# A change to a kernel

A Trainium2 kernel in raw Bass. Each change is traced through the code before it is run; then its result is given, and at the end why.

## The inputs

From the reference program:

~~~python
D_MODEL = 1024
BATCH = 1
SEQ = 256
DEPTH = 2
FOX_HEADS = 4
FOX_HEAD_DIM = 64
MOBA_HEADS = 4
MOBA_HEAD_DIM = 64
MOBA_BLOCK = 256
MOBA_TOPK = 3
MOBA_Q_CHUNK = 32
MLA_HEADS = 8
MLA_NOPE_DIM = 64
MLA_ROPE_DIM = 32
MLA_V_DIM = 64
MLA_Q_RANK = 256
MLA_KV_RANK = 128
ROPE_THETA = 10000.0
T5_BUCKETS = 32
T5_MAX_DISTANCE = 128
Q_BLOCK = 128
D_FF = -(-8 * D_MODEL // (3 * 256)) * 256
RMS_EPS = 1e-6
FOX_W = FOX_HEADS * FOX_HEAD_DIM
MOBA_W = MOBA_HEADS * MOBA_HEAD_DIM
MLA_W = MLA_HEADS * MLA_V_DIM
MIX_WIDTH = FOX_W + MOBA_W + MLA_W
IN_SIZES = (FOX_W, FOX_W, FOX_W, FOX_HEADS, MOBA_W, MOBA_W, MOBA_W, MLA_Q_RANK, MLA_KV_RANK, MLA_ROPE_DIM)
IN_WIDTH = 3 * FOX_W + FOX_HEADS + 3 * MOBA_W + MLA_Q_RANK + MLA_KV_RANK + MLA_ROPE_DIM
DEPTH_2 = 4
CHUNK = 64
N_MIXERS = 3
NORM_EPS = 1e-6
N_SUBLAYER_NORMS = 6
HG_EXPAND = 128
HG_HEADS = D_MODEL // HG_EXPAND
HG_F_DIM = HG_HEADS * HG_EXPAND
HG_V_DIM = D_MODEL // HG_HEADS
HG_BLOCK = 16
HG_MID = HG_BLOCK // 2
def setup_inputs(seed=0):
    out = dict(first_inputs(seed))
    for name, value in second_inputs(seed + 1).items():
        if name != "x":
            out[name + "_2"] = value
    return out
def setup_inputs(seed=0):
    import zlib
    import numpy as np
    out = dict(_drawn_inputs(seed))
    spreads = {}
    factors = {}
    for name, (base, spread) in spreads.items():
        noise = np.random.default_rng([zlib.crc32(name.encode()), seed]).standard_normal(out[name].shape)
        drawn = base * np.exp(spread * noise) if base else spread * noise
        out[name] = __import__('jax').numpy.asarray(drawn.astype(out[name].dtype))
    for name, factor in factors.items():
        out[name] = (out[name] * factor).astype(out[name].dtype)
    return out
~~~

## The kernel

This version passes the check below. Parts that the changes do not touch are left out, as marked.

~~~python
from contextlib import ExitStack, contextmanager
import numpy as np
import concourse.bass as bass
from concourse import mybir
F32 = mybir.dt.float32
F32R = mybir.dt.float32r
U32 = mybir.dt.uint32
ALU = mybir.AluOpType
ACT = mybir.ActivationFunctionType
AXX = mybir.AxisListType.X
P = 128
S = 256
NT = S // P
D = 1024
KD = D // P
# ... lines 16 to 27 left out
ROPE = 32
MLA_QK = HD + ROPE
MLA_H = 8
HB = 16
NHB = P // HB
ADA_W = 2 * D
# ... lines 34 to 56 left out
def constants():
# ... lines 58 to 66 left out
    half = ROPE // 2
    inv = (f(1.0) / (f(10000.0) ** (np.arange(half, dtype=f) / f(half)))).astype(f)
    ang = np.arange(S, dtype=f)[:, None] * inv[None]
    for n, fn in (("cos", np.cos), ("sin", np.sin)):
        c[n] = fn(ang).astype(f).reshape(NT, P, half).transpose(1, 0, 2).reshape(P, -1)
# ... lines 72 to 91 left out
class Steps:
# ... lines 93 to 108 left out
    def at(self, name, back=0):
        if name not in self.table:
            return 1
        sem, value, where = self.table[name]
        mine = {i: reg for i, reg, _ in self.loops}
        for i in where:
            if i not in mine:
                value += (self.trips[i] - 1) * self.per.get((i, sem.name), 0)
        if back:
            value -= back * self.per.get((self.loops[-1][0], sem.name), 0)
        for i in where:
            if i in mine:
                value = mine[i] * self.per.get((i, sem.name), 0) + value
        return value
    def units(self, value, which, ring=None):
        for i, reg, units in self.loops:
            value = reg * (16 * units[which] // ring if ring else units[which]) + value
# ... lines 126 to 132 left out
        before, r, n = dict(self.count), self.r, self.n
# ... lines 134 to 143 left out
def program(nc, A, out, table, per, trips):
    ctx = ExitStack()
    with ctx:
        def sb(name, shape, dt=F32):
            return ctx.enter_context(nc.sbuf_tensor(name, shape, dt))
# ... lines 149 to 160 left out
        ones = sb("ones", [P, P])
# ... lines 162 to 167 left out
        at = [0]
        def m(shape):
            n = int(np.prod(shape))
            v = M[:, at[0]:at[0] + n]
            at[0] += n
            assert at[0] <= M.shape[1], at[0]
            names = "abcd"[:len(shape)]
            if len(shape) == 1:
                return v
            return v.rearrange(f"p ({' '.join(names)}) -> p {' '.join(names)}", **dict(zip(names[1:], shape[1:])))
# ... lines 178 to 181 left out
        Bt = ctx.enter_context(nc.psum_tensor("B", [P, 4, 512], F32))
        B = [Bt[:, i, :] for i in range(4)]
# ... lines 184 to 210 left out
        vector_step, gpsimd_step = sem("vector_step"), sem("gpsimd_step")
# ... lines 212 to 221 left out
        early_summed, tables_loaded, forget_loaded = sem("early_summed"), sem("tables_loaded"), sem("forget_loaded")
# ... lines 223 to 232 left out
        acc = m([ADA_W])
# ... lines 234 to 258 left out
        at[0] = 0
        scan_mask = m([2 * S]); intra = m([4 * P]); cross = m([4 * P // 2]); tile_mask = m([4 * (NHB + 1)])
        hv, hg = m([NT, D]), m([NT, D])
        hq, hf, hk, hl = (m([2, S]) for _ in range(4))
        hb = hf
        osq, hd = (tmp[:, i * 512:i * 512 + 512].rearrange("p (a b) -> p a b", a=2) for i in range(2))
        hstat = m([16])
        q_r, k_r, q_i, k_s = ([m([2, S]) for _ in range(2)] for _ in range(4))
        e_b = m([2, S])
        ends, sums = m([4, NHB + 1]), m([4, NHB + 1])
        gaps, falls = m([4, NHB * NHB]), m([4, NHB * NHB])
        start_fall = m([2, NHB])
        q_x = [m([2, P]) for _ in range(2)]
        far_keys, far_queries, key_end = m([4, P]), m([4, P]), m([2, P])
        ksT, S0, atm = m([2, P]), m([2, P]), m([4, P])
        hgrn_row = m([S])
        ho = xn
        at[0] = 0
        dbias = m([DIFF_H, S])
        cdist = m([S])
        dq, dk = m([DIFF_H, S]), m([DIFF_H, S])
        dv = m([NT, D])
        dss, dp = m([4, S]), m([4, S])
        dt1, dw = m([2, S]), m([2, S])
        dpT = m([3, P])
        dstat = m([4, 32])
        o_hi = [a_both[0][:, 0:2]] + [h_hi[:, 2 * u:2 * u + 2] for u in range(1, 4)]
        o_lo = [a_both[1][:, 0:2]] + [h_lo[:, 2 * u:2 * u + 2] for u in range(1, 4)]
        lamrow = m([4, HD])
        lam2 = m([16])
        diff_row = m([S])
        do = xn
        at[0] = 0
        band = m([4, S + P])
        pu = m([4, NT, CH])
        def pooled_parts(g):
            if g == POOL_ORDER[0]:
                return a_both[0][:, 0:2], a_both[1][:, 0:2]
            return h_hi[:, 2 * g:2 * g + 2], h_lo[:, 2 * g:2 * g + 2]
        rows_c, ident_c = tmp[:, 0:P], tmp[:, P:P + 8]
# ... lines 299 to 306 stand in the diff
            return w[r0:r0 + k * P, :].rearrange("(k p) n -> p k n", p=P)
        hgrn_units = [(g * D + c * CH) for c in range(4) for g in ((1, 0, 2, 3) if c else (2, 3, 1, 0))]
        def gains(p):
            if p[0] in "MF":
                a, b = {"M": (C_MIXA, C_MIXB), "F": (C_FFNA, C_FFNB)}[p[0]]
                return (lambda k: col[:, a + k:a + k + 1]), (lambda k: col[:, b + k:b + k + 1])
            c = C_SUB + (3 * int(p[0]) + "amb".index(p[1])) * KD
            return (lambda k: col[:, c + k:c + k + 1]), None
        def hgrn_bank(t, g):
            return 2 * t if g else 4 + 2 * t
        names = [f"{i}{c}" for i in range(4) for c in "amb"]
        input_of = dict(zip(names, ["F1"] + names))
        next_of = {p: n for n, p in input_of.items()}
        following = dict(zip(["M0", "F0", "M1", "F1"] + names[:-1], ["F0", "M1", "F1"] + names))
        def paired(p):
            return p[0] == "F" or p[1] in "ab" or p in ("0m", "3m")
        def folded(p):
            return p is not None and p[0] not in "MF" and p[1] in "ab"
        def turned_bank(p, t, k):
            if part_of(p) == 2:
                b = ((0, 1) if p in ("0m", "2m", "3m") else (2, 3)) + (4 + 2 * t, 5 + 2 * t)
                return B[b[k // 2]][:, (k % 2) * P:(k % 2) * P + P]
            return B[4 + 2 * t + k // 4][:, (k % 4) * P:(k % 4) * P + P]
        def part_of(p):
            return 2 if unscaled(p) or modulated(p) else 4
        def modulated(p):
            return p in ("F0", "M1", "F1")
        def wide(p, tag):
            return folded(p) and tag in ("second", "loop")
        def unscaled(p):
            return folded(p) or p in UNSCALED_MIXERS
        inverse_row = xn[:, 0, 0:S]
        inverse_diagonal = xn[:, 1, 0:S]
        gate_scaled = xn[:, 0, 2 * S:4 * S]
        low_part = xn[:, 1, 2 * S:4 * S]
        GATE_BANKS, UP_BANKS = (3, 0), (1, 2)
        diff_values, diff_turned = (3, 7, 3, 3), (3, 7, 0, 1)
        def diff_scores(j, g):
            return B[(4 if j < 12 else 0) + g][:, 0:S]
# ... lines 346 to 349 left out
            for other, jobs in jobs_of(p).items():
                if other == place:
                    return before + i
                before += len(jobs)
        def chunks_of(p):
            return [f"c{c}" for c in range(2, NCH - 1)] if jobs_of(p) else ["loop"]
        def tiles_of(v, t):
            return v[:, t * P:t * P + (t + 1) * P]
        def group_banks(kind):
            return {"fox": (5,), "mla": (0, 1), "moba": (2,)}[kind]
        @block.sync
        def _(sp):
            st = steps(sp, output_stored)
            def load(src, k=KD):
                slot = st.r % RING
                sp.wait_ge(unit_split, st.units(st.r + 1, 0))
                st.apart()
                n = src.shape[-1]
                sp.dma_start(shape3(raw[slot][:, 0:k * n], k) if k > 1 else raw[slot][:, 0:n], src)\
                    .then_inc(unit_loaded[slot], 16)
                st.r += 1
                st.n += 1
            def pair_of_blocks(p, w, parts, which):
                for half in range(2):
                    src = wrows(w, half * D // 2, KD // 2).rearrange("p k (m n) -> p k m n", m=parts)
                    slot = st.r % RING
                    dst = raw[slot][:, 0:KD * CH].rearrange("p (k two n) -> p k two n", k=KD // 2, two=2)
                    sp.wait_ge(unit_split, st.units(st.r + 1, 0))
                    sp.dma_start(dst[:, :, 0], src[:, :, which, 0:CH]).then_inc(pair_loaded[half], st.step(f"{p}.pair{half}", pair_loaded[half], 16))
                    sp.dma_start(dst[:, :, 1], src[:, :, which + 1, 0:CH]).then_inc(unit_loaded[slot], 16)
                    st.r += 1
                    st.n += 1
            def pair_of_columns(w, c, n):
                for half in range(2):
                    load(wrows(w, half * D // 2, KD // 2)[:, :, c:c + n], KD // 2)
            def ada_unit(l, third, k):
                load(A["w_ada"][l][k * P:k * P + P, third * ADA_W:third * ADA_W + ADA_W], 1)
                st.n -= 1
            def scale_unit(i):
# ... lines 389 to 395 stand in the diff
                def jobs(place):
                    for n, (what, i) in enumerate(jobs_of(p).get(place, ()), job_number(p, place, 0) or 0):
                        slot = n % RING
                        if n >= RING:
                            sp.wait_ge(job_summed, n - RING + 1)
                        if n == 0 or p == "F1":
                            sp.wait_ge(vector_step, st.at(f"M{p[1]}.x1"))
                        if what in ("gate", "scale"):
                            layer, c = (int(p[1]), 2 * ADA_W + D) if what == "gate" else (1, 2 * ADA_W)
                            src = A["w_ada"][layer][2 * i * P:2 * i * P + 2 * P, c:c + D].rearrange("(k p) n -> p k n", p=P)
                            sp.dma_start(shape3(job_raw[slot], 2), src).then_inc(job_loaded[slot], 16)
                        else:
                            src = A["w_ada"][1][i * P:i * P + P, what * ADA_W:what * ADA_W + ADA_W]
                            sp.dma_start(job_raw[slot], src).then_inc(job_loaded[slot], 16)
                def gate(i):
                    load(wgu[:, bass.ds(i * CH, CH)].rearrange("(k p) n -> p k n", p=P))
                def up(i):
                    load(wgu[:, bass.ds(i * CH + FF, CH)].rearrange("(k p) n -> p k n", p=P))
                def down(i):
                    load(wdn[bass.ds(i * CH, CH), :].rearrange("(k p) n -> p k n", p=P), 2)
                pair_of_blocks(p, wgu, 2, 0)
                gate(1)
                up(1)
                down(0)
                if jobs_of(p):
                    for c in range(1, NCH - 1):
                        jobs(f"E{c}")
                        gate(c + 1)
                        jobs(f"A{c}")
                        up(c + 1)
                        down(c)
                    jobs(f"E{NCH - 1}")
                else:
                    with st.loop(p, NCH - 3, STEP_UNITS) as j:
                        gate(j + 2)
                        up(j + 2)
                        down(j + 1)
                    gate(NCH - 1)
                    up(NCH - 1)
# ... lines 435 to 439 left out
            def early_unit(k):
                i = k - EARLY_DIRECT
                sp.dma_start(early_raw[i], A["w_ada"][0][k * P:k * P + P, 0:ADA_W]).then_inc(early_loaded[i], 16)
# ... lines 443 to 446 left out
            for t in range(NT):
                sp.dma_start(x[:, t, :], A["x"][0, t * P:t * P + P, :]).then_inc(x_loaded, st.step("x.loaded", x_loaded, 16))
            for k in EARLY_SUMMED:
                early_unit(k)
            for l in range(LAYERS):
# ... lines 452 to 456 left out
                for e in MIX_LOADS[l]:
# ... lines 458 to 466 left out
                    if l == 0 and e == "v_f":
                        for dst, src in ((tri.rearrange("p a b -> p (a b)"), A["K_tri"]), (cs[:, 0].rearrange("p a b -> p (a b)"), A["K_cos"]),
                                         (cs[:, 1].rearrange("p a b -> p (a b)"), A["K_sin"]), (causal, A["K_causal"])):
                            sp.dma_start(dst, src).then_inc(tables_loaded, st.step("tables", tables_loaded, 16))
# ... lines 471 to 495 left out
            for t in range(NT):
                sp.wait_ge(vector_step, st.at(f"3b.x{t}"))
                sp.dma_start(out[0, t * P:t * P + P, :], x[:, t, :]).then_inc(output_stored, st.step(f"out{t}", output_stored, 16))
            sp.wait_ge(output_stored, st.at("out1"))
        @block.tensor
        def _(pe):
# ... lines 502 to 509 left out
            def unit(rounded=False, half=None):
                if half:
                    pe.wait_ge(scalar_step, st.at(f"{half}.lead.rounded"))
# ... lines 513 to 520 left out
            def stationary(o, name, ready=None, kt=KD, halfway=None):
                hi, lo = unit()
                for c in range(2):
                    if halfway and c:
                        halfway()
                    for k in range(kt):
                        if ready and c == 0 and k % 4 == 0:
                            pe.wait_ge(vector_step, st.at(f"{ready}.h{NT - 1}.{k // 4}"))
                        s = slice(k * CH + c * P, k * CH + c * P + P)
# ... lines 530 to 532 left out
            def stationary_wide(banks, name, halfway=None):
                hi, lo = unit()
                for c in range(2):
                    if halfway and c:
                        halfway()
                    for k in range(KD):
                        s = slice(k * CH + c * P, k * CH + c * P + P)
# ... lines 540 to 542 left out
            def rounded_first(o, name, halfway=None):
                split = st.units(st.r + 1 + RING, 0)
                hi, lo = unit(True)
                part = lambda k, c: slice(k * CH + c * P, k * CH + c * P + P)
# ... lines 547 to 557 left out
            def moving(os, name, n, lh, ll, kt, stride, halfway=None, by=lambda v: v):
                hi, lo = unit()
                for t in range(NT):
                    if halfway and t:
                        halfway()
                    for c, (o, w) in enumerate(os[t]):
                        for k in range(kt):
                            s = slice(k * stride + c * 512, k * stride + c * 512 + w)
# ... lines 566 to 573 left out
            def into_y_tile(t, hi, lo, lh, ll, first, last, follower=None, halfway=None):
                for k in range(2):
                    if halfway and k:
                        halfway()
                    for c in range(2):
                        if follower and k == 1:
                            turned_input(follower, 0, c)
                        s = slice(k * D + c * 512, k * D + c * 512 + 512)
# ... lines 582 to 603 left out
            def idle_products(n, bank):
                for _ in range(n):
                    pe.matmul(bank[:, 0:P], ident[:, :], ones[:, :], start=True, stop=True)
# ... lines 607 to 617 left out
            def first_pair_folded(p, banks, names):
                units = [unit(), unit(half=p)]
                rounded, split = st.units(st.n, 1), st.units(st.r + RING, 0)
                first, second = (by_tokens(w, half, banks) for half, w in enumerate(units))
# ... lines 622 to 627 left out
                pe.wait_ge(vector_step, st.at(f"{p}.lead.half"))
# ... lines 629 to 644 left out
            def first_pair(p, banks, names, n=2 * CH):
                if modulated(p):
# ... lines 647 to 649 left out
                    if p == "M1":
                        pe.wait_ge(job_summed, st.at("M1.acc_scale"))
                        sum_columns("M1.cols_scale", acc_scale, B[banks[1]])
                    else:
                        idle_products(6, spare)
# ... lines 655 to 660 left out
                    idle_products(5, spare)
# ... lines 662 to 665 left out
                else:
                    units = [unit(True)]
                    split = st.units(st.r + RING, 0)
                    pe.wait_ge(vector_step, st.at(f"{p}.lead.half"))
# ... lines 670 to 678 left out
            def next_columns(p):
                if p == "F0":
                    pe.wait_ge(vector_step, st.at("F0.post"))
                    pe.wait_ge(job_summed, st.at("M1.acc0"))
                    sum_columns("M1.cols0", acc_next, B[3])
                    return
                if p == "M0":
                    pe.wait_ge(st.sem_of("M0.acc1"), st.at("M0.acc1"))
                    sum_rows("M0.rows1", acc[:, 0:D], (0, 1))
                pe.wait_ge(vector_step, st.at(f"{p}.ob3"))
                sum_columns(f"{p}.cols1", acc[:, D:2 * D], B[3])
            def by_tokens(w, half, banks, n=2 * CH):
                hi, lo = w
                def work(t, ready, part=None, ks=range(KD // 2)):
                    out = B[banks[t]][:, 0:n]
                    for i in ks:
                        k = half * KD // 2 + i
                        if ready and k % part_of(ready) == 0:
                            pe.wait_ge(vector_step, st.at(f"{ready}.h{t}.{k // part_of(ready)}"))
                        s = slice(i * n, i * n + n)
# ... lines 699 to 708 left out
            def stationary_half(o, w, c, name=None):
                hi, lo = w
                for k in range(KD):
                    s = slice(k * CH + c * P, k * CH + c * P + P)
# ... lines 713 to 715 left out
            def moving_half(o, w, t, name=None):
                hi, lo = w
                for k in range(KD):
                    s = slice(k * CH, k * CH + CH)
# ... lines 720 to 780 left out
            def mixer1(l):
# ... lines 782 to 786 left out
                def at(e):
                    st.r = first + MIX_LOADS[l].index(e)
# ... lines 789 to 801 left out
                if l == 0:
                    idle_products(4, B[7])
# ... lines 804 to 823 left out
                def scores(j):
# ... lines 825 to 837 left out
                    for t in range(NT):
                        o, qs, w = tiles_of(B[j % 2], t), slice(t * P, t * P + P), (t + 1) * P
# ... lines 840 to 890 left out
                def dense(s):
# ... lines 892 to 914 left out
                    elif s == 11:
# ... lines 916 to 918 left out
                        if l:
                            pe.wait_ge(st.sem_of(f"{p}.acc1"), st.at(f"{p}.acc1"))
                            sum_rows(f"{p}.rows1", acc[:, 0:D], (6, 7))
# ... lines 922 to 925 left out
                for s in range(19):
# ... lines 927 to 929 left out
                    if s == 17 and l == 0:
                        pe.wait_ge(vector_step, st.at("M0.acc2"))
                        sum_columns("M0.cols2", tmp, B[7])
                    elif s == 17:
                        pe.wait_ge(vector_step, st.at(f"{p}.m14"))
                        idle_products(6, B[0])
# ... lines 936 to 961 left out
            def sum_columns(name, src, o, by=ones[:, :], which=None):
                for k in range(src.shape[1] // P) if which is None else which:
                    mm = pe.matmul(o[:, k:k + P], src[:, k * P:k * P + P], by, start=True, stop=True)
                mm.then_inc(tensor_step, st.step(name))
            def hgrn(p):
# ... lines 967 to 976 left out
                def near_scores(c):
# ... lines 978 to 983 left out
                    for h in range(2):
                        for t in range(NT):
                            ts = slice(t * P, t * P + P)
# ... lines 987 to 996 left out
                def far_scores(c):
# ... lines 998 to 1002 left out
                    for i in range(4):
                        h, t = divmod(i, NT)
                        half = slice(i * P // 2, i * P // 2 + P // 2)
                        late = q_i[c % 2][:, h, t * P:t * P + P].rearrange("p (b two j) -> p b two j", two=2, j=HB)[:, :, 1, :]
                        pe.matmul(B[bo][:, half].rearrange("p (b j) -> p b j", j=HB), k_s[c % 2][:, h, t * P:t * P + P], late,
# ... lines 1008 to 1083 left out
            def diff(p):
                units = {}
                def half(e, c):
# ... lines 1087 to 1094 left out
                def scores(j):
# ... lines 1096 to 1102 left out
                    for g in range(2):
                        part = slice(g * HD, g * HD + HD)
# ... lines 1105 to 1155 left out
                half("k0", 0)
                half("k0", 1)
# ... lines 1158 to 1160 left out
                for s in range(19):
                    for e in dense.get(s, ()):
                        half(e[0:2], "ab".index(e[2]))
# ... lines 1164 to 1175 left out
                    if s == 16:
                        pe.wait_ge(vector_step, st.at(f"{p}.m15"))
                        idle_products(7, B[0])
# ... lines 1179 to 1185 left out
            def pooling(p):
# ... lines 1187 to 1198 left out
                pe.wait_ge(scalar_step, st.at(f"{p}.p{second}.ev"))
                for g in (first, second, third):
                    banded(g)
                tokens(fourth)
                hi, lo = unit()
                for g in POOL_ORDER:
                    if g == second:
                        banded(fourth)
                    pe.wait_ge(vector_step, st.at(f"{p}.pt{g}"))
                    for c in range(2):
                        for k in range(2):
                            s = slice((2 * g + k) * CH + c * P, (2 * g + k) * CH + c * P + P)
                            parts = pooled_parts(g)
                            mm = mm3(B[g][:, c * S:c * S + S], hi[:, s], lo[:, s], tokens_of(parts[0][:, k]), tokens_of(parts[1][:, k]), k == 0, k == 1)
                    if g != POOL_ORDER[-1]:
                        mm.then_inc(tensor_step, st.step(f"{p}o.tr{g}"))
                g = POOL_ORDER[-1]
                mm.then_inc(unit_multiplied, st.step(f"{p}o.tr{g}", unit_multiplied))
                for n in (0, 2):
                    pair = POOL_ORDER[n:n + 2]
                    into_y_pair(p, [f"{p}.out{v}" for v in pair],
                                [(h_hi[:, 2 * v:2 * v + 2], h_lo[:, 2 * v:2 * v + 2]) for v in pair], n == 0, n == 2,
                                lambda t, i: None if t else pe.wait_ge(vector_step, st.at(f"{p}o.h{pair[i]}")))
            def bias_rows():
                pe.wait_ge(gpsimd_step, st.at("t5.lhs"))
                pe.wait_ge(t5_loaded, st.at("t5.loaded"))
                for h in range(4):
                    mm = pe.matmul(B[h][:, 0:T5_W], t5_lhs[0:33, h * P:h * P + P], bucket[0:33, :],
                                   start=True, stop=True)
                mm.then_inc(tensor_step, st.step("t5.rows"))
            def columns(name, n, b, src):
                pe.wait_ge(st.sem_of(f"{name}.loaded"), st.at(f"{name}.loaded"))
                st.apart()
                pe.transpose(B[b][:, 0:n], src[0:n, :], ident[0:n, 0:n]).then_inc(tensor_step, st.step(f"{name}.T"))
            pe.wait_ge(c_loaded, st.at("c.loaded"))
            pe.transpose(B[4][:, 0:8], rows_c[0:8, :], ident_c[0:8, 0:8]).then_inc(tensor_step, st.step("c.T"))
            pe.wait_ge(scalar_step, st.at("c.col"))
            pe.wait_ge(early_loaded[0], 16)
# ... lines 1237 to 1256 stand in the diff
                    columns("L1", 27, 2, rows)
                elif c == 2:
                    columns("V", 96, 3, rows_v)
                    pe.wait_ge(scalar_step, st.at("L1.col"))
                    columns("W", 43, 2, rows_w)
                elif c == 4:
                    pe.wait_ge(scalar_step, st.at("W.col"))
                    pe.wait_ge(job_summed, st.at("F0.acc2"))
                    sum_rows("F0.rows2", acc[:, D:2 * D], (2, 3))
            def gate_of_last(c):
                if c == 6:
                    pe.wait_ge(job_summed, st.at("F1.acc2"))
                    sum_rows("F1.rows2", acc[:, D:2 * D], (2, 3))
            mixer1(0)
            ffn("F0", between_chunks)
            mixer1(1)
            ffn("F1", gate_of_last)
            pe.wait_ge(vector_step, st.at("F1.post"))
            for i in range(4):
                ffn(f"{i}a")
                (hgrn, diff, pooling)[i % 3](f"{i}m")
                ffn(f"{i}b")
        @block.scalar
        def _(act):
            st = steps(act, scalar_step)
            def hi(n):
                act.wait_ge(unit_loaded[st.r % RING], st.units(16 * (st.r // RING + 1), 0, RING))
                act.wait_ge(unit_multiplied, st.units(st.n + 1, 1))
                act.activation(w_hi[st.n % RING][:, 0:n], raw[st.r % RING][:, 0:n], ACT.Copy).then_inc(unit_rounded, 1)
                st.r += 1
                st.n += 1
            def hi_lead(p, n):
                if paired(following[p]):
                    act.wait_ge(pair_loaded[0], st.at(f"{following[p]}.pair0"))
                hi(n)
            def wait_pair(p):
                if paired(p):
                    act.wait_ge(pair_loaded[1], st.at(f"{p}.pair1"))
            def hi_half(p, n, half):
                if half == 0:
# ... lines 1297 to 1299 left out
                s = slice(half * n // 2, half * n // 2 + n // 2)
                i = act.activation(w_hi[st.n % RING][:, s], raw[st.r % RING][:, s], ACT.Copy)
                if half == 0:
# ... lines 1303 to 1309 left out
            def square(name, i, src):
                st.apart()
                act.drain()
                act.activation(junk[:, 0:src.shape[-1]], src, ACT.Square, accum_out=stat[:, 0, i:i + 1]).then_inc(scalar_step, st.step(name))
# ... lines 1314 to 1386 left out
            def ffn(p, lead, after=lambda c: None):
                def move_low(p, tag, which, banks):
                    for c in range(2):
                        mm = copy(low_part[:, c * S:c * S + S], B[banks[c]][:, S:2 * S])
                    mm.then_inc(scalar_step, st.step(f"{p}.{tag}.{which}_low"))
# ... lines 1392 to 1681 left out
            def diff(p):
# ... lines 1683 to 1691 left out
                def move_turned(j):
# ... lines 1693 to 1696 left out
                    s = slice(t * P, (2 * t + 1) * P)
# ... lines 1698 to 1749 left out
            def pooling(p):
                def first_values(u, which):
                    act.wait_ge(unit_multiplied, st.at(f"{p}.p{second}"))
                    for t, b in enumerate((first, second)):
                        mm = act.activation(pu[:, u, t], which(B[b]), ACT.Identity, scale=stat[:, 2, t:t + 1])
# ... lines 1755 to 1844 left out
        def _(dve):
# ... lines 1846 to 1851 left out
            def lo_first(p, n):
# ... lines 1853 to 1856 left out
                lo_part(0, n // 2).then_inc(vector_step, st.step(f"{p}.lead.half"))
# ... lines 1858 to 1883 left out
            def boundary(done, p, n=0, factor=1.0, lead=0):
                def post_norm(t):
# ... lines 1886 to 1889 left out
                    for c in range(2):
                        s = slice(c * 512, c * 512 + 512)
# ... lines 1892 to 1897 left out
                def post_norm_halves(t):
# ... lines 1899 to 1902 left out
                    for g in range(2):
                        s = slice(g * 512, g * 512 + 512)
# ... lines 1905 to 1908 left out
                    for g in range(2):
                        s = slice(g * 512, g * 512 + 512)
# ... lines 1911 to 1966 left out
            def ffn(p, lead, after=lambda c: None):
                def jobs(place):
                    for n, (what, i) in enumerate(jobs_of(p).get(place, ()), job_number(p, place, 0) or 0):
# ... lines 1970 to 1973 left out
                        if what in ("gate", "scale"):
                            o, tag = (acc[:, D:2 * D], f"{p}.even{i}") if what == "gate" else (acc_scale, f"M1.scale_even{i}")
# ... lines 1976 to 1984 left out
                        else:
                            o = acc if what else acc_next
                            if i == 0:
                                dve.wait_ge(bias_loaded, st.at("M1.bias1" if what else "M1.bias_scale"))
                            dve.scalar_tensor_tensor(o, v, col[:, C_C + i:C_C + i + 1], o, ALU.mult, ALU.add)\
                                .then_inc(job_summed, st.step(f"M1.acc{what}", job_summed))
                def join(tag, which, banks):
                    dve.wait_ge(scalar_step, st.at(f"{p}.{tag}.{which}_low"))
                    for c in range(2):
                        s = slice(c * S, c * S + S)
                        i = tt(gate_scaled[:, s], B[banks[c]][:, 0:S], low_part[:, s], ALU.add)
                    i.then_inc(vector_step, st.step(f"{p}.{tag}.{which}_joined"))
                    dve.wait_ge(vector_step, st.at(f"{p}.{tag}.{which}_joined"))
# ... lines 1998 to 2050 left out
                dve.wait_ge(unit_multiplied, st.at(f"{p}.last.up"))
                tt(halves(tmp[:, 2 * S:4 * S]), shuffled(tmp[:, 0:2 * S]), shuffled(B[1]), ALU.mult)\
                    .then_inc(vector_step, st.step(f"{p}.last.mul"))
                dve.wait_ge(scalar_step, st.at(f"{p}.last.ahi"))
                tt(last_rows[1], tmp[:, 2 * S:4 * S], last_rows[0].bitcast(F32), ALU.subtract)\
                    .then_inc(vector_step, st.step(f"{p}.last.act"))
                if lead:
                    lo(lead)
            def lead_out():
                for _ in range(3):
                    lo(2 * D)
            def rest_out():
                lo(2 * D)
                lo(LEAD)
            LEAD, MIX_LEAD = KD * CH, KD // 2 * LATENTS
            def mac(p, third, k, o):
                if k == 0:
                    dve.wait_ge(bias_loaded, st.at(f"{p}.bias{third}"))
                dve.wait_ge(unit_loaded[st.r % RING], st.units(16 * (st.r // RING + 1), 0, RING))
                dve.wait_ge(unit_split, st.units(st.r + RING, 0))
                dve.scalar_tensor_tensor(o, raw[st.r % RING][:, 0:ADA_W], col[:, C_C + k:C_C + k + 1], o,
                                                 ALU.mult, ALU.add).then_inc(unit_split, st.step(f"{p}.acc{third}", unit_split))
                st.r += 1
            def first_mac(k):
                dve.wait_ge(unit_loaded[st.r % RING], st.units(16 * (st.r // RING + 1), 0, RING))
                dve.wait_ge(unit_split, st.units(st.r + RING, 0))
                v, c = raw[st.r % RING][:, 0:ADA_W], col[:, C_C + k:C_C + k + 1]
                i = dve.scalar_tensor_tensor(acc, v, c, acc, ALU.mult, ALU.add) if k else ts(acc, v, c, None)
                i.then_inc(unit_split, st.step("M0.ring", unit_split))
                st.r += 1
            def early_mac(i):
                k = EARLY_SUMMED[i]
                dve.wait_ge(early_loaded[k - EARLY_DIRECT], 16)
                if i:
                    dve.wait_ge(early_summed, i)
                else:
                    dve.wait_ge(unit_split, st.at("M0.ring"))
                v, c = early_raw[k - EARLY_DIRECT], col[:, C_C + k:C_C + k + 1]
                if i < len(EARLY_SUMMED) - 1:
# ... lines 2090 to 2097 stand in the diff
                tt(col[:, C_PART:C_PART + KD], B[3][:, 0:KD], col[:, C_BIAS:C_BIAS + KD], ALU.add).then_inc(vector_step, st.step("M0.part.0"))
                dve.scalar_tensor_tensor(col[:, C_PART + KD:C_PART + 2 * KD], B[3][:, KD:2 * KD], 1.0,
                                         col[:, C_BIAS + KD:C_BIAS + 2 * KD], ALU.add, ALU.add).then_inc(vector_step, st.step("M0.part.1"))
            def first_half_modulation(g):
                dve.wait_ge(vector_step, st.at("M0.part.1"))
                dve.wait_ge(tensor_step, st.at(f"M0.cols0.{g}"))
                s = lambda c: slice(c + 4 * g, c + 4 * g + 4)
                tt(col[:, s(C_PART + KD)], B[2 - g][:, s(KD)], col[:, s(C_PART + KD)], ALU.add)
                tt(col[:, s(C_MIXB)], B[2 - g][:, s(0)], col[:, s(C_PART)], ALU.add)
                dve.drain()
                tt(col[:, s(C_MIXA)], col[:, s(C_PART + KD)], col[:, s(C_MIX)], ALU.mult).then_inc(vector_step, st.step(f"M0.ada0.{g}"))
            def first_modulation(l):
                dve.wait_ge(scalar_step, st.at(f"L{l}.col"))
                dve.wait_ge(tensor_step, st.at(f"M{l}.cols0"))
                ts(col[:, C_MIXB:C_MIXB + KD], B[3][:, 0:KD], 1.0, None)
                dve.scalar_tensor_tensor(col[:, C_MIXA:C_MIXA + KD], B[3][:, KD:2 * KD], 1.0, col[:, C_MIX:C_MIX + KD],
                                         ALU.add, ALU.mult).then_inc(vector_step, st.step(f"M{l}.ada0"))
            def ffn_scale(p, cols, o):
                dve.wait_ge(tensor_step, st.at(f"{p}.{cols}"))
                dve.scalar_tensor_tensor(col[:, C_FFNA:C_FFNA + KD], o[:, 0:KD], 1.0,
                                         col[:, C_FFN:C_FFN + KD], ALU.add, ALU.mult).then_inc(vector_step, st.step(f"{p}.ada2"))
            def next_columns(p):
                if p == "M1":
                    first_modulation(1)
                    return
                l = p[1]
                dve.wait_ge(tensor_step, st.at(f"M{l}.cols1"))
                ts(col[:, C_FFNB:C_FFNB + KD], B[3][:, 0:KD], 1.0, None).then_inc(vector_step, st.step(f"M{l}.ada1"))
            def gate_gain(p, g, rows, gains, banks):
                dve.wait_ge(tensor_step, st.at(rows))
                dve.wait_ge(st.sem_of(gains), st.at(gains))
                for c in range(2):
                    tt(g[:, c * 512:c * 512 + 512], g[:, c * 512:c * 512 + 512], B[banks[c]], ALU.mult)\
                        .then_inc(vector_step, st.step(f"{p}.post"))
            def mixer1(l):
                p = f"M{l}"
                first = st.r - 2
                def at(e):
                    st.r = first + MIX_LOADS[l].index(e)
# ... lines 2137 to 2139 left out
                def mac_of(i):
                    if l == 0:
                        at(f"m{i}")
                        mac(p, 1, i, acc)
# ... lines 2144 to 2301 left out
            def hgrn(p):
# ... lines 2303 to 2306 left out
                def forget(c):
# ... lines 2308 to 2312 left out
                    tt(halves_pair(hf), shuffled_pair(B[0]), halves_pair(spread(hgrn_row, slice(0, P))), ALU.mult).then_inc(vector_step, st.step(f"{p}.f{c}.ev"))
# ... lines 2314 to 2343 left out
                def products(c):
                    i = c % 2
                    dve.wait_ge(unit_multiplied, st.at(f"{p}.q{c}"))
                    tt(halves_pair(hq), shuffled_pair(B[1]), halves_pair(spread(hgrn_row, slice(0, P))), ALU.mult).then_inc(vector_step, st.step(f"{p}.q{c}.ev"))
# ... lines 2348 to 2364 left out
                def far(c):
# ... lines 2366 to 2368 left out
                    shape = lambda v: v.rearrange("p (b j) -> p b j", j=HB)
                    dve.copy_predicated(late, shape(cross.bitcast(U32)), shape(B[1 if c == 3 else 5][:, 0:2 * P])).then_inc(vector_step, st.step(f"{p}.level{c}"))
# ... lines 2371 to 2447 left out
            def diff(p):
# ... lines 2449 to 2456 left out
                def move_keys(u):
                    dve.wait_ge(unit_multiplied, st.at(f"{p}.k{u}"))
                    b = B[(0, 2, 2, 0)[u]]
                    tt(halves_pair(dk[:, 2 * u:2 * u + 2, :]), shuffled_pair(b), halves_pair(spread(diff_row, slice(0, P))), ALU.mult)\
# ... lines 2461 to 2610 left out
            for i in range(len(EARLY_SUMMED)):
# ... lines 2612 to 2655 left out
        def _(pool):
            st = steps(pool, gpsimd_step)
            def rms(name, after, i0, i1, n, i2=1):
                pool.wait_ge(scalar_step, st.at(after))
                st.apart()
                a = slice(i0, i1, i2)
# ... lines 2662 to 2674 left out
            def unshifted(p, t):
                for g in range(4):
                    unshifted_part(p, t, g)
            def unshifted_part(p, t, g):
                c = C_MIXB if p[0] == "M" else C_FFNB
                b = col[:, c:c + KD]
                n = part_of(p)
                pool.wait_ge(scalar_step, st.at(f"{p}.hh{t}.{g}"))
                pool.tensor_tensor(shape3(xn[:, t, n * g * P:n * g * P + n * P], n),
                                   h_hi[:, n * g:n * g + n, t, :].bitcast(F32),
                                   b[:, n * g:n * g + n].unsqueeze(2).to_broadcast([P, n, P]), ALU.subtract)\
                    .then_inc(gpsimd_step, st.step(f"{p}.unshifted{t}.{g}"))
            def boundary(post, p):
                for t in range(NT):
# ... lines 2689 to 2694 left out
                    if modulated(p):
                        for g in (2 * t, 2 * t + 1):
                            unshifted_part(p, 0, g)
# ... lines 2698 to 2720 left out
            def group_norm(p, kind):
                n, a, b = GROUPS[kind]
                both = slice(n, n + 4, 3)
# ... lines 2724 to 2731 left out
            def mixer1(l):
# ... lines 2733 to 2762 left out
                half = ROPE // 2
                for tag, v, heads in (("q", qlat, MLA_H), ("k", None, 1)):
                    if v is None:
                        x1 = lat[:, :, 384:384 + half]
                        x2 = lat[:, :, 384 + half:384 + ROPE]
                        o1, o2 = krot[:, :, 0:half], krot[:, :, half:ROPE]
                        c_, s_ = cs[:, 0], cs[:, 1]
                        r = [m_[:, 0:NT * half].rearrange("p (t d) -> p t d", t=NT) for m_ in rot]
                    else:
                        x1, x2 = v[:, :, :, HD:HD + half], v[:, :, :, HD + half:]
                        o1, o2 = x1, x2
                        c_, s_ = (cs[:, i].unsqueeze(2).to_broadcast([P, NT, heads, half]) for i in range(2))
# ... lines 2775 to 2788 left out
            def hgrn(p):
# ... lines 2790 to 2793 left out
                for c in range(4):
# ... lines 2795 to 2799 left out
                    def scaled(o, v, by):
                        return pool.tensor_tensor(o, v, by.unsqueeze(3).to_broadcast([P, o.shape[1], o.shape[2], HB]), ALU.mult)
# ... lines 2802 to 2836 left out
                    pool.dma_start(lamrow.rearrange("p a b -> p (a b)"), A["diff_lambda_2"].rearrange("a b c -> a (b c)").to_broadcast([P, 4 * HD]))\
                        .then_inc(vectors_loaded, st.step(f"{p}.const", vectors_loaded, 16))
                else:
                    pool.dma_start(band.rearrange("p a b -> p (a b)"), A["K_band"])\
                        .then_inc(vectors_loaded, st.step(f"{p}.const", vectors_loaded, 16))
            def layer_vectors(l, name):
                for v, r, k in (("g_mix_pre", 0, 8), ("g_ffn_pre", 8, 8), ("g_group", 16, 8), ("g_q_lat", 24, 2),
                                ("g_kv_lat", 26, 1)):
                    pool.dma_start(rows[r:r + k, :], vec(A[v], l))\
                        .then_inc(vectors_loaded, st.step(f"{name}.{v}", vectors_loaded, 16))
                st.alias(f"{name}.loaded", f"{name}.g_kv_lat")
            def forget_row(l):
                pool.dma_start(bforget, A["b_forget"][l:l + 1, :].to_broadcast([P, 4]))\
                    .then_inc(forget_loaded, st.step(f"L{l}.forget", forget_loaded, 16))
            pool.memset(half_power[:, :], -0.5)
            pool.memset(ones[:, :], 1.0).then_inc(gpsimd_step, st.step("half"))
            pool.dma_start(rows[27:43, :], A["b_ada"][0:1, 0:ADA_W].rearrange("a (k p) -> (a k) p", p=P))\
                .then_inc(vectors_loaded, st.step("L0.bias", vectors_loaded, 16))
            layer_vectors(0, "L0")
            pool.wait_ge(gpsimd_step, st.at("half"))
            pool.memset(t5_lhs[32:33, :], NEG).then_inc(gpsimd_step, st.step("t5.masked"))
            pool.wait_ge(t5_loaded, st.at("t5.loaded"))
            pool.wait_ge(gpsimd_step, st.at("t5.masked"))
            for h in range(4):
                d = pool.tensor_copy(t5_lhs[0:32, h * P:h * P + P], lat[0:32, 0, h:h + 1].to_broadcast([32, P]))
            d.then_inc(gpsimd_step, st.step("t5.lhs"))
            pool.wait_ge(gpsimd_step, st.at("t5.lhs"))
            def gain_row(name, g, l):
                v = A["g_mix_post" if name[0] == "M" else "g_ffn_post"]
                pool.dma_start(post[g][:, :], v[l:l + 1, :].to_broadcast([P, D]))\
                    .then_inc(post_gain_loaded[g], st.step(f"{name}.gain", post_gain_loaded[g], 16))
            boundary(None, "M0")
            pool.memset(logf, 0.0)
            pool.memset(qf, 0.0)
            pool.memset(kf, 0.0)
            pool.memset(km, 0.0).then_inc(gpsimd_step, st.step("zeros.all"))
            pool.wait_ge(gpsimd_step, st.at("zeros.all"))
            for v, even, odd in ((qf, 96, 32), (kf, HD, 0)):
                pool.memset(v[even:even + 1, 0:4:2, :], 1.0)
# ... lines 2876 to 2888 stand in the diff
            pool.wait_ge(t5_moved, st.at("t5.out"))
            pool.dma_start(t5_bias, skew[:, 0:P * T5_W].rearrange("h (p j) -> p h j", j=T5_W)[:, :, P - 1:P - 1 + S])\
                .then_inc(t5_returned, st.step("t5.bias", t5_returned, 16))
            gain_row("M0", 0, 0)
            gain_row("F0", 1, 0)
            mixer1(0)
            boundary("M0", "F0")
            pool.wait_ge(tensor_step, st.at("M0.cols1"))
            acc_bias(2, 0, acc)
            pool.wait_ge(vector_step, st.at("M0.x1"))
            gain_row("M1", 0, 1)
            acc_bias(0, 1, acc_next)
            scale_bias()
            layer_vectors(1, "L1")
            forget_row(1)
            pool.wait_ge(vector_step, st.at("F0.h1.3"))
            for i in range(4):
                for j in range(3):
                    pool.dma_start(rows_v[(3 * i + j) * 8:(3 * i + j) * 8 + 8, :],
                                   A["norm_gains_2"][i, 2 * j:2 * j + 1, :].rearrange("a (k p) -> (a k) p", p=P))\
                        .then_inc(gains_loaded, st.step("W.loaded", gains_loaded, 16))
            for v, r, k in (("hgrn_lb_raw_2", 0, 32), ("hgrn_gnorm_2", 32, 2), ("diff_subln_2", 34, 1),
                            ("pool_scale_2", 35, 8)):
                pool.dma_start(rows_w[r:r + k, :], A[v].rearrange("a (k p) -> (a k) p", p=P))\
                    .then_inc(gains_loaded, st.step("W.loaded", gains_loaded, 16))
            st.alias("V.loaded", "W.loaded")
            pool.wait_ge(tensor_step, st.at("F0.rows2"))
            acc_bias(1, 1, acc)
            boundary("F0", "M1")
            pool.wait_ge(vector_step, st.at("F0.x1"))
            gain_row("F1", 1, 1)
            mixer1(1)
            boundary("M1", "F1")
            pool.wait_ge(tensor_step, st.at("M1.cols1"))
            acc_bias(2, 1, acc)
            def post_gain(s):
                i, j = divmod(s, 3)
                if s >= 2:
# ... lines 2927 to 2944 left out
def kernel(**inputs):
# ... lines 2946 to 2949 left out
    def build(table, per, trips):
        nc = _bacc.Bacc("TRN2", target_bir_lowering=False, num_devices=1)
        A = {k[3:]: nc.dram_tensor(k, a.shape, mybir.dt.from_np(a.dtype), kind="ExternalInput").ap()
# ... lines 2953 to 2961 left out
~~~

## The check

Each version is built for the chip and then run in the instruction-level simulator with its race detector on. The run must end, and the outputs must be finite and agree with the reference within bounds. A version can fail by a data race, a semaphore race, a deadlock, NaN or inf, wrong values, a read of memory that it has not written, or a refusal by the build. The simulator fills memory that was never written with NaN and refuses most reads of bytes that still belong to an earlier tile.

## Change 1, to the kernel above

~~~diff
--- before.py
+++ after.py
@@ -299,8 +299,6 @@
         bucket = tmp[:, 3 * P:3 * P + T5_W]
         rows_v, rows_w = (xn[:, 1, i * P:i * P + P] for i in range(2))
         EARLY_DIRECT, EARLY_SUMMED = 3, (4, 5, 6, 7)
-        def half_columns(v, g):
-            return v.rearrange("p (a b) -> p a b", a=2)[:, :, g * (v.shape[1] // 4):(g + 1) * (v.shape[1] // 4)]
         def cols(w, c0, n):
             return w[:, c0:c0 + n].rearrange("(k p) n -> p k n", p=P)
         def wrows(w, r0, k):
@@ -389,7 +387,7 @@
                 c = 2 * ADA_W
                 src = A["w_ada"][0][2 * i * P:2 * i * P + 2 * P, c:c + D].rearrange("(k p) n -> p k n", p=P)
                 if i == 0:
-                    sp.wait_ge(early_summed, len(EARLY_SUMMED) + 1)
+                    sp.wait_ge(early_summed, len(EARLY_SUMMED) + 3)
                     sp.wait_ge(tensor_step, st.at("M0.direct"))
                 sp.dma_start(shape3(scale_raw[i], 2), src).then_inc(scale_loaded[i], 16)
             def ffn(p, wgu, wdn):
@@ -1237,20 +1235,24 @@
             sum_columns("M0.direct", early_raw[0], B[3], col[:, C_C + EARLY_DIRECT:C_C + EARLY_DIRECT + 1].to_broadcast([P, P]))
             pe.wait_ge(t5_loaded, st.at("t5.loaded"))
             columns("L0", 43, 2, rows)
+            idle_products(10, B[7])
             pe.wait_ge(vector_step, st.at("M0.part.1"))
             bias_rows()
             for t in range(NT):
+                idle_products(5, B[7])
                 pe.wait_ge(scalar_step, st.at(f"M0.xn{t}"))
                 for k in range(KD):
                     mm = pe.transpose(B[4 + 2 * t + k // 4][:, (k % 4) * P:(k % 4) * P + P], xn[:, t, k * P:k * P + P], ident[:, :])
                     if k % 4 == 3:
                         mm.then_inc(tensor_step, st.step(f"M0.tr{t}.{k // 4}"))
             pe.wait_ge(scalar_step, st.at("t5.ev"))
+            idle_products(12, B[0])
             pe.wait_ge(gpsimd_step, st.at("zeros"))
             st.r += RING
             for g in range(2):
-                pe.wait_ge(early_summed, len(EARLY_SUMMED) + g)
-                sum_columns(f"M0.cols0.{g}", acc, B[2 - g], which=[k + 4 * g for k in (0, 1, 2, 3, 8, 9, 10, 11)])
+                for a in range(2):
+                    pe.wait_ge(early_summed, len(EARLY_SUMMED) + 2 * g + a)
+                    sum_columns(f"M0.cols0.{g}", acc, B[2 - g], which=[k + 4 * g + KD * a for k in range(4)])
             pe.wait_ge(vector_step, st.at("M0.ada0.1"))
             def between_chunks(c):
                 if c == 1:
@@ -2090,8 +2092,9 @@
                     dve.scalar_tensor_tensor(acc, v, c, acc, ALU.mult, ALU.add).then_inc(early_summed, 1)
                 else:
                     for g in range(2):
-                        o = half_columns(acc, g)
-                        dve.scalar_tensor_tensor(o, half_columns(v, g), c, o, ALU.mult, ALU.add).then_inc(early_summed, 1)
+                        for a in range(2):
+                            s = slice(a * D + g * 512, a * D + g * 512 + 512)
+                            dve.scalar_tensor_tensor(acc[:, s], v[:, s], c, acc[:, s], ALU.mult, ALU.add).then_inc(early_summed, 1)
             def direct_part():
                 dve.wait_ge(scalar_step, st.at("L0.col"))
                 dve.wait_ge(tensor_step, st.at("M0.direct"))
@@ -2876,13 +2879,12 @@
                 d = pool.memset(v[odd:odd + 1, 1:4:2, :], 1.0)
             d.then_inc(gpsimd_step, st.step("zeros"))
             pool.wait_ge(gpsimd_step, st.at("zeros"))
-            unshifted_part("M0", 1, 0)
+            for t, g in ((1, 0), (0, 1), (1, 1)):
+                unshifted_part("M0", t, g)
             pool.wait_ge(vector_step, st.at("M0.h0.0"))
             pool.memset(tmp[:, :], 0.0).then_inc(gpsimd_step, st.step("M0.zero_scale"))
             pool.wait_ge(gpsimd_step, st.at("M0.zero_scale"))
             pool.dma_start(tmp[0:1, :], A["b_ada"][0:1, 2 * ADA_W:2 * ADA_W + D]).then_inc(scale_bias_loaded, 16)
-            unshifted_part("M0", 0, 1)
-            unshifted_part("M0", 1, 1)
             pool.wait_ge(tensor_step, st.at("M0.cols0.1"))
             acc_bias(1, 0, acc)
             forget_row(0)
~~~

### Trace

1. The diff in order:
- `half_columns` is removed.
- `scale_unit(0)` on sync waits for `early_summed` at 4+3 = 7 instead of 5.
- Tensor gains 10 idle products into `B[7]` after `columns("L0", ...)`, 5 more into `B[7]` before each tile's transposes, and 12 into `B[0]` after `t5.ev`.
- The `M0.cols0.{g}` sums are split into two calls per g, each with its own `early_summed` wait.
- The last `early_mac` writes four contiguous quarters of `acc` instead of two strided halves.
- Pool issues `unshifted_part` for (0,1) and (1,1) before the memset of `tmp` and the scale-bias DMA, instead of after them.

2. Removed helper. `half_columns` is used in the printed code only by the last `early_mac`, and both uses go. Whether an omitted line calls it cannot be seen. The omitted parts are declared untouched.

3. Counts of `early_summed`. `EARLY_SUMMED` has 4 entries. Trips i = 0, 1, 2 add 1 each, reaching 3. Trip i = 3 adds 1 for (g,a) = (0,0), (0,1), (1,0), (1,1), giving 4, 5, 6, 7. Tensor waits for `4 + 2*g + a`: 4, 5, 6, 7 in the same order. Sync waits for 7, the final value, so all reads of the early buffers by these sums are complete before the scale DMA starts. All increments come from vector, a strict FIFO, so no other increment can fill a wait.

4. Regions. Vector's slice is `a*D + g*512`: [0,512), [1024,1536), [512,1024), [1536,2048). Tensor's `which` is `k + 4*g + 8*a`, k = 0..3. For (0,0) the blocks are 0..3, columns 0..511. For (0,1) they are 8..11, columns 1024..1535. For (1,0) they are 4..7, and for (1,1) 12..15, columns 1536..2047. Each sum reads exactly the quarter just signalled, while vector writes disjoint quarters. The four together cover `acc`, 2048 wide.

5. Does the last mac read a stale `acc`? The Trainium skill says a same-engine read-after-write on vector needs a semaphore. Trip 3 begins with `dve.wait_ge(early_summed, i)` at 3, so trip 2 has completed. The quarters do not overlap, so none needs a wait on another. In-place [128,512] fp32 with a column scalar is legal.

6. Where do the column sums land? `sum_columns` writes `o[:, k:k + P]` with k up to 15, using `ones` as the moving operand. For g = 0, a = 0 writes columns 0..130 and a = 1 writes 8..138 of `B[2]`. All columns of one block's product are equal, and overlapping columns are overwritten later. What is read for g = 0? `B[2][:, s(0)]` is columns 0..3 and `s(KD)` is 8..11. Column 0 is last written by k = 0, since later k start at 1 and above. Column 3 is last written by k = 3; column 8 is rewritten by k = 8 in the second call. The order of k stays ascending, as before. For g = 1, columns 4..7 and 12..15 of `B[1]` likewise. Each product starts afresh with `start=True`, so nothing accumulates wrongly.

7. The name `M0.cols0.0` is now stepped twice. Does a waiter meet the first increment? `at` uses the table's entry; printed code already steps one name repeatedly, such as `W.loaded` and `M0.acc1`, and waits through it for the whole set. With the last value recorded, vector waits for both calls before reading the bank. The body of `step` is left out. If the first value stayed recorded, vector would read `B[2]` columns 8..11 too early; the loop waits on `tables`, `W.loaded` and `x.loaded` would then also be short, so the last value is the consistent reading.

8. Idle products into `B[7]`. Each writes columns 0..127. Tile 0's transposes go to `B[4]` and `B[5]`, tile 1's to `B[6]` and `B[7]`. The last idle group on `B[7]` precedes the k = 4..7 transposes of tile 1, which then overwrite it in program order. A reader of `B[7]` is released only by `M0.tr1.1`, later than all of them. No printed earlier reader of `B[7]` exists. Matmuls complete in order, so there is no conflict.

9. Idle products into `B[0]`. `bias_rows` fills `B[0]` to `B[3]`, and scalar moves them out. The line directly before is `pe.wait_ge(scalar_step, st.at("t5.ev"))`, which is the release of the bias rows. The next printed writes are to `B[2]` and `B[1]`.

10. Operands of the first idle group: `ident` and `ones`. `ident` is already an operand of the `columns("L0", ...)` transpose right before, after the `t5_loaded` wait. `ones` is new here. Its writer is `pool.memset(ones[:, :], 1.0)` with the step `half`. Formerly the first printed read came after `t5.lhs` and `zeros`. Now tensor has waited for `c.loaded`, `c.col`, `early_loaded[0]`, `t5.loaded` and `L0.loaded`. The last counts pool DMAs issued behind the memset on pool's queue, with no wait on `half` between them.

11. Does that order the memset? Issue behind an instruction is not its completion, and pool itself waits on a semaphore between memset and DMA of `tmp`. So `L0.loaded` alone is a program-order link, not a completion wait. Whether `c.col` or an omitted tensor preamble waits on `half` is not printed. In time, the memset is the second pool instruction, while several HBM DMAs and a transpose chain come first, so the bytes would be present. NaN is unlikely; a reported race remains possible. The later idle groups follow `bias_rows`, whose `t5.lhs` wait covers `ones`, because pool waits on `half` before it produces that step.

12. Pool reorder. `unshifted_part("M0", 0, 1)` and (1,1) wait for `hh0.1` and `hh1.1`, which need the second half of the modulation, `ada0.1`. That needs `M0.cols0.1`, which needs `early_summed` 7 and `zeros`. Pool has stepped `zeros` already, so there is no cycle in printed lines. A cycle would need an engine in that chain to wait on `scale_bias_loaded` or `M0.zero_scale` before `hh0.1` or `hh1.1`. Sync's scale units start only after `early_summed` 7, and their consumer is left out. The sum `M0.cols2` from `tmp` comes at s = 17, much later.

13. Memory of the moved calls. They read `h_hi` and `col`, and write `xn[:, t, 512:1024]`. Neither touches `tmp`. Each waits for its own `hh`, which follows the transposes that read `xn`. The bias columns for g = 1 are written before `hh` of g = 1. Pool cannot clear `tmp` earlier than before, so no reader of `tmp` is newly exposed.

14. Weighing. Counts, quarters, banks and pool order all close in the printed code. The riskiest new access is the early read of `ones`; the nearest closing line is the `L0.loaded` wait inside `columns`, which follows DMAs queued behind the memset, and it is weaker than a completion wait. A data race there ranks first among possible faults, with a hang from the pool reorder second. The forecast leans to a pass.

Verdict before the run: it passes the check (chance of passing: 66 in 100).

### Result

The version failed with a data race.

~~~text
RaceCondition: Single-core race (core 0)
READ(ones) without proper synchronization with prior op WRITE(ones) which is Pool instruction #6, but this READ is only synchronized with Pool instructions through #4.
Prior Instruction I-18645 :  PL Memset out=[dt.float32@ones_set:[[128, 128], [1, 128]]] mode=Const constant=1065353216  update:S[gpsimd_step]++1
Current Instruction I-1030 :  PE Matmult out=[dt.float32@Y_set+1536:[[2048, 128], [1, 128]]] in=[dt.float32@ones_set:[[128, 128], [1, 128]], dt.float32@ident_set:[[128, 128], [1, 128]]] start_tensor_calc=True stop_tensor_calc=True tile_size=(128, 128) tile_position=(0, 0) 
~~~

## Trying a fix

Steps 10 and 11 found it: PE matmul I-1030, from `idle_products(10, B[7])`, reads `ones`, which Pool memset I-18645, Pool instruction #6, writes; the read is ordered only through Pool #4. Tensor must wait for `half`, the memset's own step.

~~~diff
--- before.py
+++ after.py
@@ -1236,4 +1236,5 @@
             pe.wait_ge(t5_loaded, st.at("t5.loaded"))
             columns("L0", 43, 2, rows)
+            pe.wait_ge(gpsimd_step, st.at("half"))
             idle_products(10, B[7])
             pe.wait_ge(vector_step, st.at("M0.part.1"))
~~~

The `half` increment is attached to the memset of `ones`, so the new wait orders that write before the first idle read and all later ones. Pool itself waits for `half` before stepping `t5.masked`, so no later increment can fill the count. Pool reaches the memset without waiting on tensor in printed lines, so no cycle appears. The remaining risk is a second fault in the repeated `M0.cols0` names or the pool reorder. Chance of passing: 86 in 100.

The patched version passed the check.

The run confirms that the wait on `half` removes the race and that no second fault shows; the patched version was not run on a chip. The patch cures the fault and keeps every part of the change. It holds the 10 idle products until the memset is complete. "Tensor must wait for `half`" is too strong: moving the idle products behind `bias_rows`, whose `t5.lhs` wait follows pool's wait on `half`, would also order the read, but shift the filler.

## Why change 1 failed

The deciding rule is in the Trainium skill's architecture overview: engines run in parallel and meet only through semaphores. Before the change, the first printed matmul with `ones` stood in `M0.cols0.0`, behind `bias_rows`, whose `t5.lhs` step pool issues only after its own wait on `half`. Harm on a chip is unclear and not run: a late memset could only feed stale bytes to products in `B[7]`, which tile 1's transposes overwrite.

The trace in hindsight. Step 11 reached the right place, calling the link through `L0.loaded` "a program-order link, not a completion wait", and then closed it with "In time, the memset is the second pool instruction ... the bytes would be present". Elapsed time is no ordering, and the check runs a race detector. Step 14 repeated this by naming that wait "the nearest closing line" and forecasting a pass. No printed tensor wait on `gpsimd_step` precedes the first idle group; the first is `t5.lhs` in `bias_rows`. That comparison showed the gap before the run.

The second risk, a hang from the pool reorder, did not come true: the patched version keeps the reorder and passed.

To carry over. When a change adds a filler matmul earlier in the tensor stream, treat its operands as real reads: find a wait for the increment of the operand's writer (for a compute writer, the increment of a later compute instruction of its engine, or one that engine issues behind a drain, serves too), or for a step that some engine issued after it had waited for such an increment, directly or through a chain of such waits. A DMA issued behind a compute writer on the same queue, with neither such a wait nor a drain before it, does not serve.
